# A change to a kernel

A Trainium2 kernel in Tile for eight cores. Each change is traced through the code before it is run; then its result is given, and at the end why.

## The inputs

From the reference program:

~~~python
D_MODEL = 2048
BATCH = 1
SEQ = 256
DEPTH = 1
HEAD_DIM = 64
N_Q_HEADS = 16
N_KV_HEADS = 4
Q_PER_KV = N_Q_HEADS // N_KV_HEADS
ATTN_WIDTH = N_Q_HEADS * HEAD_DIM
KV_WIDTH = N_KV_HEADS * HEAD_DIM
WINDOW = 128
BLOCK = 128
NUM_BUCKETS = 32
MAX_EXACT = NUM_BUCKETS // 2
MAX_DISTANCE = 128
CONV_CHANNELS = D_MODEL // 2
CONV_WIDTH = 31
D_FF = ((8 * D_MODEL + 3 * 256 - 1) // (3 * 256)) * 256
EPS = 1e-6
IN_SIZES = [ATTN_WIDTH, KV_WIDTH, KV_WIDTH, CONV_CHANNELS, CONV_CHANNELS, D_MODEL, D_MODEL]
IN_WIDTH = sum(IN_SIZES)
IN_SPLITS = [int(s) for s in np.cumsum(IN_SIZES)[:-1]]
N_MOD = 6
kernel_name = "hybrid_swa_sink_conformer_conv_gated_block"
_drawn_inputs = setup_float32
def setup_float32(seed: int = 0) -> dict:
    key = jax.random.key(0)
    ks = jax.random.split(key, 24)
    nrm = lambda k, shape, s: jax.random.normal(k, shape, jnp.float32) * s
    d = D_MODEL
    return {
        "x": nrm(ks[0], (BATCH, SEQ, d), 1.0),
        "c": nrm(ks[1], (BATCH, d), 1.0),
        "w_ada": nrm(ks[2], (DEPTH, d, N_MOD * d), 0.5 * d ** -0.5),
        "b_ada": nrm(ks[3], (DEPTH, N_MOD * d), 0.02),
        "norm_mix_g": 1.0 + nrm(ks[4], (DEPTH, d), 0.02),
        "w_in": nrm(ks[5], (DEPTH, d, IN_WIDTH), d ** -0.5),
        "q_norm_g": 1.0 + nrm(ks[6], (DEPTH, HEAD_DIM), 0.02),
        "k_norm_g": 1.0 + nrm(ks[7], (DEPTH, HEAD_DIM), 0.02),
        "attn_sinks": nrm(ks[8], (DEPTH, N_Q_HEADS), 0.5),
        "rel_bias": nrm(ks[9], (NUM_BUCKETS, N_Q_HEADS), 0.5),
        "w_attn_out": nrm(ks[10], (DEPTH, ATTN_WIDTH, d), ATTN_WIDTH ** -0.5),
        "conv_w": nrm(ks[11], (DEPTH, CONV_WIDTH, CONV_CHANNELS), CONV_WIDTH ** -0.5),
        "conv_b": nrm(ks[12], (DEPTH, CONV_CHANNELS), 0.02),
        "conv_ln_g": 1.0 + nrm(ks[13], (DEPTH, CONV_CHANNELS), 0.02),
        "conv_ln_b": nrm(ks[14], (DEPTH, CONV_CHANNELS), 0.02),
        "w_conv_out": nrm(ks[15], (DEPTH, CONV_CHANNELS, d), CONV_CHANNELS ** -0.5),
        "w_mix_out": nrm(ks[16], (DEPTH, d, d), d ** -0.5),
        "norm_ffn_g": 1.0 + nrm(ks[17], (DEPTH, d), 0.02),
        "w_ffn_in": nrm(ks[18], (DEPTH, d, 2 * D_FF), d ** -0.5),
        "w_ffn_out": nrm(ks[19], (DEPTH, D_FF, d), D_FF ** -0.5),
    }
def setup_float32(seed=0):
    import zlib
    import numpy as np
    out = dict(_drawn_inputs(seed))
    spreads = {}
    factors = {'b_ada': 2.994,
     'norm_mix_g': 8.0,
     'q_norm_g': 8.0,
     'k_norm_g': 8.0,
     'attn_sinks': 139.947,
     'rel_bias': 3.959,
     'conv_b': 8.0,
     'conv_ln_g': 29.52,
     'conv_ln_b': 30.882,
     'norm_ffn_g': 8.0}
    for name, (base, spread) in spreads.items():
        noise = np.random.default_rng([zlib.crc32(name.encode()), seed]).standard_normal(out[name].shape)
        drawn = base * np.exp(spread * noise) if base else spread * noise
        out[name] = __import__('jax').numpy.asarray(drawn.astype(out[name].dtype))
    for name, factor in factors.items():
        out[name] = (out[name] * factor).astype(out[name].dtype)
    return out
def setup_inputs():
    return {k: jnp.asarray(v).astype(jnp.bfloat16) for k, v in setup_float32(0).items()}
~~~

## The kernel

This version passes the check below.

~~~python
import math
import numpy as np
import ml_dtypes
import concourse.bass as bass
import concourse.tile as tile
from concourse import mybir
from concourse.kernels.custom_comms.operand import get_peer_info
from concourse.libnrt import PhysicalAddress
from concourse.replica_groups import get_cc_xor_peer_info, logical_to_physical_core_id
F32 = mybir.dt.float32
BF = mybir.dt.bfloat16
ACT = mybir.ActivationFunctionType
ALU = mybir.AluOpType
AX = mybir.AxisListType
ET = mybir.EngineType
D = 2048
NCORE = 8
FF = 5632
FS = FF // NCORE
EPS = 1e-6
ALL8 = ("core_a", "core_b", "hbm")
OWN = ("hbm", "core_a", "core_b")
NEG = -1e30
def input_shard_spec():
    last2 = (None, ALL8)
    own2, own3 = (None, OWN), (None, None, OWN)
    return {
        "x": (None, None, "hbm"),
        "norm_mix_g": own2,
        "norm_ffn_g": own2,
        "attn_sinks": last2,
        "rel_bias": last2,
        "conv_w": (None, None, ALL8),
        "conv_b": last2,
        "conv_ln_g": last2,
        "conv_ln_b": last2,
        "w_attn_out": own3,
        "w_conv_out": own3,
        "w_mix_out": own3,
        "w_ffn_out": own3,
    }
def block_of(r):
    return (r & 1) * 4 + (r >> 1)
def _buckets():
    n = np.arange(128)
    nf = np.maximum(n, 1).astype(np.float32)
    large = 16 + (np.log(nf / np.float32(16)) / np.float32(math.log(128 / 16)) * np.float32(16)).astype(np.int32)
    large = np.minimum(large, 31)
    return np.where(n < 16, n, large)
def _constants():
    ident = np.eye(128, dtype=np.float32)
    anti = ident[::-1]
    hot = np.zeros((128, 384), np.float32)
    bk = _buckets()
    for j in range(384):
        dist = 255 - j
        if 0 <= dist < 128:
            hot[bk[dist], j] = 1.0
        else:
            hot[32, j] = NEG
    return np.concatenate([ident, anti, hot], axis=1).astype(ml_dtypes.bfloat16)
def kernel(tc, ins, outs):
    nc = tc.nc
    out = outs[0]
    pe, dve, act, pool, sp = nc.tensor, nc.vector, nc.scalar, nc.gpsimd, nc.sync
    groups = [list(range(NCORE))]
    cbf = _constants()
    cbf_d = nc.inline_tensor(cbf, name="cbf")
    fscr = nc.dram_tensor("fscr", [2, 384], BF)
    with (
        tc.sbuf_pool(name="wp", bufs=1) as wp,
        tc.sbuf_pool(name="ap", bufs=1) as ap,
        tc.sbuf_pool(name="tp", bufs=2) as tp,
        tc.psum_pool(name="pp", bufs=6) as pp,
        tc.psum_pool(name="ps", bufs=2) as ps,
        tc.manual_schedule(engines={ET.PE, ET.Activation, ET.DVE, ET.SP, ET.Pool}),
    ):
        inflight = []
        depth = [4]
        def sp_after(ins_, prev, why):
            tc.add_manual_dep(
                ins_.ins, prev.ins.name,
                mybir.DependencyInfo(mybir.DependencyClass.Sync, mybir.DependencyReason.DATA),
                reason=why,
            )
        def stream(dst, src, after=None):
            ins_ = sp.dma_start(out=dst, in_=src)
            if after is not None:
                sp_after(ins_, after, "exchange first")
            if len(inflight) >= depth[0]:
                sp_after(ins_, inflight[-depth[0]], "stream depth")
            inflight.append(ins_)
        def kview(src, rows0, rows):
            return src[rows0:rows0 + rows, :].rearrange("(k p) c -> p k c", p=128)
        ada_off = {1: 0, 0: 8192, 2: 61440, 4: 69632, 3: 77824, 5: 69632}
        P1 = ap.tile([16, 128], BF, name="P1")
        PB = ap.tile([16, 128], BF, name="PB")
        P2 = ap.tile([34, 128], BF, name="P2")
        P3 = ap.tile([2, 128], BF, name="P3")
        xf = wp.tile([128, 2, 1024], BF, name="xf", offset=77824)
        xnT = wp.tile([128, 8, 256], BF, name="xnT", offset=61440)
        xsrc = ins["x"][0].rearrange("(t p) c -> t p c", p=128)
        act.dma_start(out=xf[:, 0, :], in_=xsrc[0])
        act.dma_start(out=xf[:, 1, :], in_=xsrc[1])
        act.dma_start(out=P1[0:16, :], in_=ins["c"].rearrange("o (k p) -> (o k) p", p=128))
        cb = ap.tile([128, 256], BF, name="cb")
        hotb = ap.tile([33, 384], BF, name="hotb")
        act.dma_start(out=cb[:, 0:128], in_=cbf_d[:, 0:128])
        pid = sp.partition_id()
        par = pid % 2
        own = par * 4 + pid // 2
        apar = act.partition_id() % 2
        vpar = dve.partition_id() % 2
        ppid = pool.partition_id()
        onesf = ap.tile([128, 128], F32, name="onesf")
        dve.memset(onesf[:], 1.0)
        mhalf = ap.tile([128, 8], F32, name="mhalf")
        dve.memset(mhalf[:], -0.5)
        rinvb = ap.tile([128, 257], F32, name="rinvb")
        dve.memset(rinvb[:], 1.0)
        zeros = ap.tile([128, 257], BF, name="zeros")
        dve.memset(zeros[:], 0.0)
        upad = ap.tile([128, 286], BF, name="upad")
        dve.memset(upad[:], 0.0)
        warm = ap.tile([128, 1], F32, name="warm")
        act.activation(warm[:], onesf[:, 0:1], ACT.Square)
        tg = ap.tile([128, 2, 512], F32, name="tg")
        st = ap.tile([128, 2, 2], F32, name="st")
        rb = ap.tile([33, 2], BF, name="rb")
        dve.memset(rb[32:33, :], 1.0)
        snk = ap.tile([128, 2], BF, name="snk")
        def late_params():
            pool.dma_start(out=hotb[:], in_=cbf_d[0:33, 256:640])
            pool.dma_start(out=cb[:, 128:256], in_=cbf_d[:, 128:256])
            pool.dma_start(out=rb[0:32, :], in_=ins["rel_bias"][:, :], allow_slow_non_contiguous=True)
            pool.dma_start(out=snk[:], in_=ins["attn_sinks"][0:1, :].to_broadcast([128, 2]))
        cf = ap.tile([128, 128], F32, name="cf")
        xs = ap.tile([128, 2, 256], BF, name="xs")
        wada = {s: wp.tile([128, 16, 256], BF, name=f"wada{s}", offset=ada_off[s]) for s in (1, 0)}
        ada_src = ins["w_ada"][0]
        def load_ada(s, k4s=range(4), after=None):
            for k4 in k4s:
                stream(wada[s][:, 4 * k4:4 * k4 + 4, :],
                       kview(ada_src[:, bass.ds(own * 256 + s * D, 256)], 512 * k4, 512), after=after)
                after = None
        wcab = wp.tile([128, 8, 2, 256], BF, name="wcab", offset=16384)
        wqkv = wp.tile([128, 8, 384], BF, name="wqkv", offset=24576)
        diag = wp.tile([128, 31, 128], BF, name="diag", offset=32768)
        wg = [wp.tile([128, 16, 256], BF, name=f"wg{i}", offset=45056 + 8192 * i) for i in range(2)]
        wco = wp.tile([128, 8, 256], BF, name="wco", offset=86016)
        wao = wp.tile([128, 8, 256], BF, name="wao", offset=90112)
        wmix = wp.tile([128, 16, 256], BF, name="wmix", offset=94208)
        win = ins["w_in"][0]
        load_ada(1)
        sp.dma_start(
            out=PB[0:12, :],
            in_=ins["b_ada"].rearrange("o (s d) -> (o s) d", s=6)[:, bass.ds(own * 256, 256)].rearrange("s (h p) -> s h p", p=128),
        )
        load_ada(0)
        pair = pid // 2
        def half_rows(h, r0, rows, col, ncol):
            base = par * 1024 if h == 0 else 1024 - par * 1024
            return win[bass.ds(base + r0, rows), :][:, bass.ds(col, ncol)].rearrange("(k p) c -> p k c", p=128)
        for k4 in range(2):
            for j, c0 in enumerate((1536, 2560)):
                stream(wcab[:, 4 * k4:4 * k4 + 4, j, :], half_rows(0, 512 * k4, 512, pair * 256 + c0, 256))
        for k4 in range(2):
            stream(wqkv[:, 4 * k4:4 * k4 + 4, 0:256], half_rows(0, 512 * k4, 512, pair * 256, 256))
        for j, c0 in enumerate((1024, 1280)):
            stream(wqkv[:, :, 256 + 64 * j:320 + 64 * j], half_rows(0, 0, 1024, pair * 64 + c0, 64))
        for i, c0 in enumerate((3584, 5632)):
            for k4 in range(4):
                stream(wg[i][:, 4 * k4:4 * k4 + 4, :], half_rows(k4 // 2, 512 * (k4 % 2), 512, own * 256 + c0, 256))
        def stream_mid():
            for s in (2, 4, 3):
                wada[s] = wp.tile([128, 16, 256], BF, name=f"wada{s}", offset=ada_off[s])
            for w, nm in ((wco, "w_conv_out"), (wao, "w_attn_out")):
                for k4 in range(2):
                    stream(w[:, 4 * k4:4 * k4 + 4, :], kview(ins[nm][0], 512 * k4, 512))
            load_ada(2)
            for k4 in range(4):
                stream(wmix[:, 4 * k4:4 * k4 + 4, :], kview(ins["w_mix_out"][0], 512 * k4, 512))
            load_ada(4)
            load_ada(3, (0, 1))
        def ffn_chunks(wfi_t, c0, cn):
            wfi = ins["w_ffn_in"][0]
            for k2 in range(8):
                for i in range(2):
                    yield (wfi_t[:, 2 * k2:2 * k2 + 2, i, c0:c0 + cn],
                           kview(wfi[:, bass.ds(pid * FS + (i * FF + c0), cn)], 256 * block_of(k2), 256))
        def feed(chunks, n, after=None):
            for _ in range(n):
                stream(*next(chunks), after=after)
                after = None
        def stream_ffn_out():
            wfo = wp.tile([128, 6, 8, 256], BF, name="wfo", offset=45056)
            wfo_src = ins["w_ffn_out"][0].rearrange("(r f) c -> f r c", r=8)
            def rows(j):
                for r4 in range(2):
                    stream(wfo[:, j, 4 * r4:4 * r4 + 4, :], wfo_src[128 * j:128 * j + 128, 4 * r4:4 * r4 + 4, :])
            for j in (0, 1, 2):
                rows(j)
            stream(wfo[0:64, 5, :, :], wfo_src[640:704, :, :])
            wada[5] = wp.tile([128, 16, 256], BF, name="wada5", offset=ada_off[5])
            load_ada(5)
            rows(3)
            rows(4)
            return wfo
        ab = ap.tile([128, 4], F32, name="ab")
        abp = ap.tile([128, 4, 4], F32, name="abp")
        ssum = ap.tile([128, 2], F32, name="ssum")
        srecv = ap.tile([128, 2], F32, name="srecv")
        crecv = ap.tile([128, 512], F32, name="crecv")
        qrecv = ap.tile([128, 2, 256], F32, name="qrecv")
        aball = ap.tile([128, 8, 4], F32, name="aball")
        h16 = [ap.tile([128, 8, 256], BF, name=f"h16{i}") for i in range(2)]
        sall = ap.tile([128, 8, 4], F32, name="sall")
        usend = ap.tile([128, 256], BF, name="usend")
        uall = ap.tile([128, 8, 256], BF, name="uall")
        asend = ap.tile([128, 256], BF, name="asend")
        aall = ap.tile([128, 8, 256], BF, name="aall")
        msend = [ap.tile([128, 2, 128], BF, name=f"msend{h}") for h in range(2)]
        mallb = ap.tile([128, 2, 8, 256], BF, name="mallb")
        mall = [mallb[:, t] for t in range(2)]
        x1send = [ap.tile([128, 2, 129 - t], BF, name=f"x1send{t}") for t in range(2)]
        x1all = [ap.tile([128, 8, 258 - 2 * t], BF, name=f"x1all{t}") for t in range(2)]
        r1col = ap.tile([128, 2], F32, name="r1col")
        r1all = ap.tile([128, 8, 2], F32, name="r1all")
        sqx = ap.tile([128, 2, 256], BF, name="sqx")
        onesb = ap.tile([128, 1], BF, name="onesb")
        gsend = [ap.tile([128, 384 if j == 3 else 256], BF, name=f"gsend{j}") for j in range(5)]
        g35 = mallb[:].rearrange("p t r f -> p (t r f)")[:, 0:3072].rearrange("p (r f) -> p r f", r=8)
        gall = [h16[0][:], h16[1][:], uall[:], g35, aall[:]]
        osend = [ap.tile([128, 256], BF, name=f"osend{t}") for t in range(2)]
        oall = [x1all[t][:].rearrange("p r f -> p (r f)")[:, 0:2048].rearrange("p (r f) -> p r f", r=8) for t in range(2)]
        identb = cb[:, 0:128]
        antib = cb[:, 128:256]
        identf = cf[:, :]
        dve.memset(onesb[:], 1.0)
        def rsqrt_pool(dst, src, n, nm):
            pool.tensor_tensor(dst, src, mhalf[:, 0:n], op=ALU.pow)
        shared = [aball[:], srecv[:], crecv[:], qrecv[:], h16[0][:], h16[1][:], sall[:], uall[:], aall[:], mallb[:], x1all[0][:], x1all[1][:],
                  r1all[:]]
        with tc.collective(replica_groups=groups, shared_outs=shared, sems=20) as cc:
            nsem = [0]
            def gather(o, i, pat):
                s = cc.sems[nsem[0]]
                nsem[0] += 1
                inc = cc.remote_dma_broadcast_einops(o, i, remote_sem=s, repeat=pat)
                cc.wait_inc(s, inc, acquire=[o])
            def swap(o, i):
                s = cc.sems[nsem[0]]
                nsem[0] += 1
                for arm in tc.SwitchCoreId([ET.Pool], n=128):
                    p = get_cc_xor_peer_info(arm.logical, 1)
                    cc.remote_dma(o, i, remote_sem=s, pid=p.peer_pid, routing_id=p.peer_routing_id, dma_engine_mask=p.peer_dma_mask)
                cc.wait_inc(s, 16, acquire=[o])
            def address(arm, r):
                lg = arm.logical - arm.logical % 8 + r
                return PhysicalAddress.from_phys(logical_to_physical_core_id(lg, 0), node_id=arm.pa.node_id)
            def collect(o, i):
                s = cc.sems[nsem[0]]
                nsem[0] += 1
                for arm in tc.SwitchCoreId([ET.Pool], n=128):
                    r = arm.logical % 8
                    root = address(arm, 0)
                    p = get_peer_info(arm.pa, root)
                    cc.remote_dma(o[:, block_of(r), :], i, remote_sem=s, pid=p.peer_pid, routing_id=p.peer_routing_id, dma_engine_mask=p.peer_dma_mask)
                    if r == 0:
                        inc = sum(bin(get_peer_info(address(arm, q), root).peer_dma_mask).count("1") for q in range(8))
                        cc.wait_inc(s, inc, acquire=[o])
            pool.dma_start(out=PB[12:14, :], in_=ins["norm_mix_g"].rearrange("o (k p) -> (o k) p", p=128))
            pool.dma_start(out=PB[14:16, :], in_=ins["norm_ffn_g"].rearrange("o (k p) -> (o k) p", p=128))
            pool.dma_start(out=P2[0:31, :], in_=ins["conv_w"][0])
            pool.dma_start(out=P2[31:32, :], in_=ins["conv_b"][:, :])
            pool.dma_start(out=P2[32:33, :], in_=ins["conv_ln_g"][:, :])
            pool.dma_start(out=P2[33:34, :], in_=ins["conv_ln_b"][:, :])
            ms = ap.tile([128, 2], F32, name="ms")
            rin = ap.tile([128, 2], F32, name="rin")
            PT = ap.tile([128, 68], F32, name="PT")
            th = ap.tile([128, 16], F32, name="th")
            cact = ap.tile([128, 16], BF, name="cact")
            convw = ap.tile([128, 31], F32, name="convw")
            lnh = ap.tile([128, 2], F32, name="lnh")
            def taps(eng, j0, j1):
                for j in range(j0, j1):
                    if eng is act:
                        act.activation(diag[:, j, :], identb, ACT.Copy, scale=convw[:, j:j + 1])
                    else:
                        eng.tensor_scalar(diag[:, j, :], identb, convw[:, j:j + 1], None, op0=ALU.mult)
            def row_stats(t):
                act.activation(tg[:, 0, :], xf[:, t, 0:512], ACT.Square, accum_out=st[:, t, 0:1])
                jd = tp.tile([128, 512], BF, name="junk", bufs=1)
                dve.scalar_tensor_tensor(jd[:], xf[:, t, 512:1024], 1.0, xf[:, t, 512:1024], op0=ALU.mult, op1=ALU.mult,
                                         accum_out=st[:, t, 1:2])
            def normalise(t):
                dve.tensor_scalar(xf[:, t, :], xf[:, t, :], rin[:, t:t + 1], None, op0=ALU.mult)
            def transpose_x(t):
                tq = pp.tile([128, 8, 128], BF, name="tq", tag="acc")
                for k in range(8):
                    pe.transpose(tq[:, k, :], xf[:, t, 128 * k:128 * k + 128], identb)
                dve.tensor_copy(xnT[:, 0:4, 128 * t:128 * t + 128], tq[:, 0:4, :])
                act.copy(xnT[:, 4:8, 128 * t:128 * t + 128], tq[:, 4:8, :])
            def heat(n):
                scratch = pp.tile([128, 256], F32, name="heat", tag="acc")
                for _ in range(n):
                    pe.matmul(scratch[:], zeros[:, 0:128], zeros[:, 0:256], start=True, stop=True)
            heat(16)
            def own_slice(t):
                pool.tensor_copy(xs[:, t, :], xf[:, t, bass.ds((ppid // 2) * 256, 256)])
            row_stats(0)
            row_stats(1)
            dve.tensor_tensor(ssum[:], st[:, :, 0], st[:, :, 1], op=ALU.add)
            swap(srecv[:], ssum[:])
            own_slice(0)
            own_slice(1)
            for i, nm in enumerate(("q_norm_g", "k_norm_g")):
                for h in range(2):
                    pool.dma_start(out=P3[i:i + 1, 64 * h:64 * h + 64], in_=ins[nm][:, :])
            ptp = ps.tile([128, 16], BF, name="ptp", tag="sm")
            pe.transpose(ptp[:], P1[:], identb[0:16, 0:16])
            dve.tensor_copy(PT[:, 0:16], ptp[:])
            heat(13)
            act.activation(th[:], PT[:, 0:16], ACT.Tanh, scale=0.5)
            dve.scalar_tensor_tensor(th[:], th[:], 1.0, PT[:, 0:16], op0=ALU.add, op1=ALU.mult)
            dve.tensor_scalar(cact[:], th[:], 0.5, None, op0=ALU.mult)
            dve.tensor_tensor(ms[:], ssum[:], srecv[:], op=ALU.add)
            dve.tensor_scalar(ms[:], ms[:], 1.0 / D, EPS, op0=ALU.mult, op1=ALU.add)
            rsqrt_pool(rin[:], ms[:], 2, "rin")
            def modulation(s, nm):
                pm = ps.tile([128, 2], F32, name=nm, tag="sm")
                for hf in range(2):
                    for k in range(16):
                        pe.matmul(pm[:, hf:hf + 1], wada[s][:, k, 128 * hf:128 * hf + 128], cact[:, k:k + 1],
                                  start=(k == 0), stop=(k == 15))
                return pm
            mods = ap.tile([128, 6, 2], F32, name="mods")
            def add_bias(s, pm):
                dve.tensor_tensor(mods[:, s, :], pm[:], PT[:, 16 + 2 * s:18 + 2 * s], op=ALU.add)
            def scale_of(dst, s, g0):
                dve.scalar_tensor_tensor(dst, mods[:, s, :], 1.0, PT[:, g0:g0 + 2], op0=ALU.add, op1=ALU.mult)
            pm1 = modulation(1, "pm1")
            ptb = ps.tile([128, 16], BF, name="ptb", tag="sm")
            pe.transpose(ptb[:], PB[:], identb[0:16, 0:16])
            dve.tensor_copy(PT[:, 16:32], ptb[:])
            add_bias(1, pm1)
            scale_of(ab[:, 0:2], 1, 28)
            heat(13)
            for t in range(2):
                normalise(t)
            pm0 = modulation(0, "pm0")
            dve.tensor_tensor(ab[:, 2:4], pm0[:], PT[:, 16:18], op=ALU.add)
            gather(aball[:], ab[:], "R p f -> S p R f")
            for t in range(2):
                transpose_x(t)
            ptp2 = ps.tile([128, 34], BF, name="ptpb", tag="sm")
            pe.transpose(ptp2[:], P2[:], identb[0:34, 0:34])
            dve.tensor_copy(PT[:, 32:66], ptp2[:])
            dve.tensor_scalar(convw[:], PT[:, 32:63], 0.5, None, op0=ALU.mult)
            dve.tensor_scalar(lnh[:], PT[:, 64:66], 0.5, None, op0=ALU.mult)
            taps(dve, 12, 16)
            heat(3)
            pwarm = pp.tile([128, 512], F32, name="pwarm", tag="acc")
            for i in range(6):
                pe.matmul(pwarm[:], zeros[:, 0:128], xnT[:, 0:2, :].rearrange("p k t -> p (k t)"), start=True, stop=True)
            def hT(k):
                return h16[k // 8][:, k % 8, :]
            dve.tensor_copy(abp[:].rearrange("p (o q) f -> p o q f", o=1),
                            aball[:].rearrange("p (q h) f -> p h q f", h=2)[:, bass.ds(vpar, 1), :, :])
            for k in range(8):
                sc_, sh_ = abp[:, k // 2, k % 2:k % 2 + 1], abp[:, k // 2, 2 + k % 2:3 + k % 2]
                if k % 3 == 2:
                    act.activation(hT(k), xnT[:, k, :], ACT.Identity, bias=sh_, scale=sc_)
                else:
                    dve.tensor_scalar(hT(k), xnT[:, k, :], sc_, sh_, op0=ALU.mult, op1=ALU.add)
            late_params()
            swap(h16[1][:].rearrange("p k t -> p (k t)"), h16[0][:].rearrange("p k t -> p (k t)"))
            taps(pool, 19, 25)
            taps(dve, 16, 19)
            taps(act, 4, 12)
            dve.tensor_copy(cf[:], identb)
            stream_mid()
            pc = [pp.tile([128, 2, 256], F32, name=f"pc{j}", tag="acc") for j in range(2)]
            for blk in range(2):
                for k in range(8):
                    for j in range(2):
                        pe.matmul(pc[j][:, blk, :], wcab[:, k, j, 128 * blk:128 * blk + 128], hT(k), start=(k == 0), stop=(k == 7))
            pb = ps.tile([2, 384], F32, name="pb", tag="sm")
            pe.matmul(pb[:], rb[:], hotb[:], start=True, stop=True)
            csend = tg[:, 0, :]
            act.copy(csend[:, 256:512], pc[1][:, bass.ds(1 - apar, 1), :].rearrange("p o f -> p (o f)"))
            dve.tensor_copy(csend[:, 0:256], pc[0][:, bass.ds(1 - vpar, 1), :].rearrange("p o f -> p (o f)"))
            swap(crecv[:], csend)
            brow = ap.tile([2, 384], BF, name="brow")
            dve.tensor_copy(brow[:], pb[:])
            pool.dma_start(out=fscr[:, :], in_=brow[:])
            bias = ap.tile([128, 2, 256], BF, name="bias")
            for h in range(2):
                v = fscr[h:h + 1, 0:1]
                toe = bass.AP(tensor=v.tensor, offset=v.offset, ap=[[1, 128], [1, 256]])
                pool.dma_start(out=bias[:, h, :], in_=toe)
            taps(pool, 25, 31)
            pq = [pp.tile([128, 384], F32, name=f"pq{t}", tag="acc") for t in range(2)]
            qsend = tg[:, 1, :].rearrange("p (t f) -> p t f", t=2)
            qs = ap.tile([128, 2, 256], F32, name="qs")
            for t in range(2):
                for k in range(8):
                    pe.matmul(pq[t][:], hT(k)[:, 128 * t:128 * t + 128], wqkv[:, k, :], start=(k == 0), stop=(k == 7))
                act.copy(qsend[:, t, 0:128], pq[t][:, bass.ds(128 - apar * 128, 128)])
                act.copy(qsend[:, t, 128:256], pq[t][:, 256:384])
            swap(qrecv[:].rearrange("p t f -> p (t f)"), tg[:, 1, :])
            def qkv_sum(t):
                dve.tensor_tensor(qs[:, t, 0:128], pq[t][:, bass.ds(vpar * 128, 128)], qrecv[:, t, 0:128], op=ALU.add)
                dve.tensor_tensor(qs[:, t, 128:256], pq[t][:, 256:384], qrecv[:, t, 128:256], op=ALU.add)
            ptq = ps.tile([128, 2], BF, name="ptq", tag="sm")
            pe.transpose(ptq[:], P3[:], identb[0:2, 0:2])
            dve.tensor_copy(PT[:, 66:68], ptq[:])
            qg = ap.tile([128, 1], F32, name="qg")
            dve.tensor_scalar(qg[:], PT[:, 66:67], 0.125, None, op0=ALU.mult)
            kg = PT[:, 67:68]
            snf = ap.tile([128, 2], F32, name="snf")
            dve.tensor_copy(snf[:], snk[:])
            nsnf = ap.tile([128, 2], F32, name="nsnf")
            dve.tensor_scalar(nsnf[:], snk[:], -1.0, None, op0=ALU.mult)
            xTp = ps.tile([128, 2, 256], BF, name="xTp", tag="sm")
            for kk in range(2):
                for t in range(2):
                    pe.transpose(xTp[:, kk, 128 * t:128 * t + 128], xs[:, t, 128 * kk:128 * kk + 128], identb)
            xT = ap.tile([128, 2, 256], F32, name="xT")
            act.copy(xT[:], xTp[:])
            pg = [pp.tile([128, 512], F32, name=f"pg{i}", tag="acc") for i in range(2)]
            def gate(i, q0, q1):
                for kk, k in [(q // 16, q % 16) for q in range(q0, q1)]:
                    pe.matmul(pg[i][:, 256 * kk:256 * kk + 256], wg[i][:, k, 128 * kk:128 * kk + 128], hT(k),
                              start=(k == 0), stop=(k == 15))
            def gate_tanh(i):
                act.activation(tg[:, i, :], pg[i][:], ACT.Tanh, scale=0.5)
            gate(0, 0, 12)
            cs = [ap.tile([128, 256], F32, name=f"cs{j}") for j in range(2)]
            for j in (1, 0):
                dve.tensor_tensor(cs[j][:], pc[j][:, bass.ds(vpar, 1), :].rearrange("p o f -> p (o f)"),
                                  crecv[:, 256 * j:256 * j + 256], op=ALU.add)
            tb = tp.tile([128, 256], F32, name="tb")
            act.activation(tb[:], cs[1][:], ACT.Tanh, scale=0.5)
            dve.scalar_tensor_tensor(upad[:, 30:286], tb[:], 1.0, cs[0][:], op0=ALU.add, op1=ALU.mult)
            pv = pp.tile([128, 256], F32, name="pv", tag="acc")
            acc = ap.tile([128, 256], F32, name="cacc")
            dve.tensor_scalar(acc[:], upad[:, 0:256], convw[:, 0:1], PT[:, 63:64], op0=ALU.mult, op1=ALU.add)
            for j in range(1, 4):
                dve.scalar_tensor_tensor(acc[:], upad[:, j:j + 256], convw[:, j:j + 1], acc[:], op0=ALU.mult, op1=ALU.add)
            for j in range(4, 31):
                pe.matmul(pv[:], diag[:, j, :], upad[:, j:j + 256], start=(j == 4), stop=(j == 30))
            wfi_t = wp.tile([128, 16, 2, 704], BF, name="wfi", offset=0)
            wfi1 = ffn_chunks(wfi_t, 0, 384)
            wfi2 = ffn_chunks(wfi_t, 384, 320)
            vb = ap.tile([128, 2, 64], BF, name="vb")
            ssq = ap.tile([128, 2, 3], F32, name="ssq")
            rq = ap.tile([128, 2, 3], F32, name="rq")
            qk = []
            def qk_stats(t):
                sq = tp.tile([128, 192], F32, name="sq")
                act.activation(sq[:], qs[:, t, 0:192], ACT.Square)
                dve.tensor_reduce(ssq[:, t, :], sq[:].rearrange("p (g d) -> p g d", d=64), axis=AX.X, op=ALU.add)
                dve.tensor_scalar(ssq[:, t, :], ssq[:, t, :], 1.0 / 64, EPS, op0=ALU.mult, op1=ALU.add)
                rsqrt_pool(rq[:, t, :], ssq[:, t, :], 3, "rq")
                act.copy(vb[:, t, :], qs[:, t, 192:256])
            def qk_scale(t):
                q_ = tp.tile([128, 256], F32, name="qk")
                dve.tensor_tensor(q_[:, 0:128].rearrange("p (h d) -> p h d", d=64), qs[:, t, 0:128].rearrange("p (h d) -> p h d", d=64),
                                  rq[:, t, 0:2].rearrange("p (h o) -> p h o", o=1).to_broadcast([128, 2, 64]), op=ALU.mult)
                dve.tensor_scalar(q_[:, 128:192], qs[:, t, 128:192], rq[:, t, 2:3], None, op0=ALU.mult)
                act.activation(q_[:, 192:256], qs[:, t, 128:192], ACT.Copy, scale=rq[:, t, 2:3])
                qk.append(q_)
            qkv_sum(0)
            qk_stats(0)
            qkv_sum(1)
            vs = ap.tile([128, 256], F32, name="vs")
            dve.tensor_tensor(vs[:], pv[:], acc[:], op=ALU.add)
            vsb = ap.tile([128, 512], BF, name="vsb")
            dve.tensor_copy(vsb[:, 0:256], vs[:])
            act.activation(vsb[:, 256:512], vs[:], ACT.Square)
            gate(0, 12, 17)
            pst = ps.tile([128, 4], F32, name="pst", tag="sm")
            for i in range(4):
                pe.matmul(pst[:, i:i + 1], vsb[:, 128 * i:128 * i + 128], onesb[:], start=True, stop=True)
            scol = ap.tile([128, 4], F32, name="scol")
            dve.tensor_copy(scol[:], pst[:])
            gather(sall[:], scol[:], "R p f -> S p R f")
            qk_stats(1)
            gate(0, 17, 32)
            qk_scale(0)
            qk_scale(1)
            qkT = []
            for i, gn_ in ((1, kg), (0, qg[:])):
                pt = ps.tile([128, 256], F32, name="pqk", tag="sm")
                for t in range(2):
                    pe.transpose(pt[:, 128 * t:128 * t + 128], qk[t][:, 128 * i:128 * i + 128], identf)
                d_ = ap.tile([128, 256], F32, name=f"qkT{i}")
                if i == 1:
                    act.activation(d_[:], pt[:], ACT.Copy, scale=gn_)
                else:
                    dve.tensor_scalar(d_[:], pt[:], gn_, None, op0=ALU.mult)
                qkT.append(d_)
            kT, qT = qkT
            gate_tanh(0)
            gate(1, 0, 4)
            lcol = ap.tile([128, 4], F32, name="lcol")
            dve.tensor_reduce(lcol[:], sall[:].rearrange("p r f -> p f r"), axis=AX.X, op=ALU.add)
            dve.tensor_scalar(lcol[:], lcol[:], 1.0 / 1024, None, op0=ALU.mult)
            lv = ap.tile([128, 4], F32, name="lv")
            dve.tensor_tensor(lv[:, 0:2], lcol[:, 0:2], lcol[:, 0:2], op=ALU.mult)
            dve.tensor_tensor(lv[:, 0:2], lcol[:, 2:4], lv[:, 0:2], op=ALU.subtract)
            dve.tensor_scalar(lv[:, 0:2], lv[:, 0:2], 0.0, EPS, op0=ALU.max, op1=ALU.add)
            lr = ap.tile([128, 4], F32, name="lr")
            rsqrt_pool(lr[:, 0:2], lv[:, 0:2], 2, "lr")
            sc = []
            for b in range(2):
                nk = 128 * (b + 1)
                s_ = [pp.tile([128, 256], F32, name=f"sc{b}{h}", tag="acc") for h in range(2)]
                for h in range(2):
                    pe.matmul(s_[h][:, 0:nk], qT[64 * h:64 * h + 64, 128 * b:128 * b + 128], kT[64 * h:64 * h + 64, 0:nk],
                              start=True, stop=False)
                for h in range(2):
                    pe.matmul(s_[h][:, 0:nk], antib, bias[:, h, 256 - nk:256], start=False, stop=True)
                sc.append(s_)
            mx = ap.tile([128, 5, 4], F32, name="mx")
            pr, prb, prT = {}, {}, {}
            def softmax_exp(b):
                nk = 128 * (b + 1)
                u2 = slice(2 * b, 2 * b + 2)
                for h in range(2):
                    dve.tensor_reduce(mx[:, 0, 2 * b + h:2 * b + h + 1], sc[b][h][:, 0:nk], axis=AX.X, op=ALU.max)
                dve.scalar_tensor_tensor(mx[:, 1, u2], mx[:, 0, u2], -1.0, nsnf[:], op0=ALU.mult, op1=ALU.min)
                dve.tensor_tensor(mx[:, 2, u2], mx[:, 1, u2], snf[:], op=ALU.add)
                for h in range(2):
                    pr[b, h] = tp.tile([128, 256], F32, name="pr", bufs=4)
                    act.activation(pr[b, h][:, 0:nk], sc[b][h][:, 0:nk], ACT.Exp, bias=mx[:, 1, 2 * b + h:2 * b + h + 1],
                                   accum_out=mx[:, 3, 2 * b + h:2 * b + h + 1])
                act.activation(mx[:, 4, u2], mx[:, 2, u2], ACT.Exp)
            def softmax_scale(b):
                nk = 128 * (b + 1)
                u2 = slice(2 * b, 2 * b + 2)
                dve.tensor_tensor(mx[:, 3, u2], mx[:, 3, u2], mx[:, 4, u2], op=ALU.add)
                dve.reciprocal(mx[:, 0, u2], mx[:, 3, u2])
                for h in range(2):
                    prb[b, h] = tp.tile([128, 256], BF, name="prb", bufs=4)
                    dve.tensor_scalar(prb[b, h][:, 0:nk], pr[b, h][:, 0:nk], mx[:, 0, 2 * b + h:2 * b + h + 1], None, op0=ALU.mult)
            def prob_transpose(b):
                ptp2 = ps.tile([128, 2, 256], BF, name="ptp2", tag="sm")
                for h in range(2):
                    for i in range(b + 1):
                        pe.transpose(ptp2[:, h, 128 * i:128 * i + 128], prb[b, h][:, 128 * i:128 * i + 128], identb)
                prT[b] = tp.tile([128, 2, 256], BF, name="prT")
                dve.tensor_copy(prT[b][:, :, 0:128 * (b + 1)], ptp2[:, :, 0:128 * (b + 1)])
            softmax_exp(0)
            dve.scalar_tensor_tensor(lr[:, 2:4], lcol[:, 0:2], -1.0, lr[:, 0:2], op0=ALU.mult, op1=ALU.mult)
            pln = ps.tile([128, 512], F32, name="pln", tag="sm")
            for i in range(4):
                pe.matmul(pln[:, 128 * i:128 * i + 128], lr[:, i:i + 1].to_broadcast([128, 128]), identf, start=True, stop=True)
            gate(1, 4, 17)
            softmax_exp(1)
            z = ap.tile([128, 256], F32, name="z")
            dve.tensor_tensor(z[:], vs[:], pln[:, 0:256], op=ALU.mult)
            dve.tensor_tensor(z[:], z[:], pln[:, 256:512], op=ALU.add)
            tz = ap.tile([128, 256], F32, name="tz")
            zb = ap.tile([128, 256], F32, name="zb")
            act.activation(tz[:], z[:], ACT.Tanh, bias=lnh[:, 1:2], scale=lnh[:, 0:1])
            act.activation(zb[:], z[:], ACT.Identity, bias=lnh[:, 1:2], scale=lnh[:, 0:1])
            softmax_scale(0)
            prob_transpose(0)
            dve.scalar_tensor_tensor(usend[:], tz[:], 1.0, zb[:], op0=ALU.add, op1=ALU.mult)
            gather(uall[:], usend[:], "R p f -> S p R f")
            softmax_scale(1)
            gate(1, 17, 28)
            prob_transpose(1)
            gate(1, 28, 32)
            pa = pp.tile([128, 256], F32, name="pa", tag="acc")
            for b in range(2):
                for i in range(b + 1):
                    for h in range(2):
                        pe.matmul(pa[64 * h:64 * h + 64, 128 * b:128 * b + 128], vb[:, i, :], prT[b][:, h, 128 * i:128 * i + 128],
                                  start=(i == 0), stop=(i == b))
            last = act.copy(asend[:], pa[:])
            gather(aall[:], asend[:], "R p f -> S p R f")
            gate_tanh(1)
            load_ada(3, (2, 3), after=last)
            feed(wfi1, 4)
            tgr = tg[:].rearrange("p i (k t) -> p i k t", t=256)
            py = [pp.tile([128, 2, 2, 128], F32, name="py", tag="acc") for t in range(2)]
            mc = []
            def project(i, t, w, src):
                ts = slice(128 * t, 128 * t + 128)
                for kk in range(2):
                    for r in range(8):
                        pe.matmul(py[t][:, i, kk, :], w[:, r, 128 * kk:128 * kk + 128], src[:, r, ts], start=(r == 0), stop=(r == 7))
            for t in range(2):
                project(0, t, wco, uall)
                mc.append(tp.tile([128, 2, 128], F32, name="mc"))
                dve.scalar_tensor_tensor(mc[t][:], tgr[:, 1, :, 128 * t:128 * t + 128], 1.0, py[t][:, 0, :, :], op0=ALU.add, op1=ALU.mult)
            for t in range(2):
                project(1, t, wao, aall)
                mt = tp.tile([128, 2, 128], F32, name="mt")
                for kk in range(2):
                    dve.scalar_tensor_tensor(mt[:, kk, :], tgr[:, 0, kk, 128 * t:128 * t + 128], 1.0, py[t][:, 1, kk, :],
                                             op0=ALU.add, op1=ALU.mult)
                    last = dve.tensor_tensor(msend[t][:, kk, :], mt[:, kk, :], mc[t][:, kk, :], op=ALU.add)
                gather(mall[t], msend[t][:].rearrange("p k f -> p (k f)"), "R p f -> S p R f")
                feed(wfi1, (0, 3)[t], after=last)
            add_bias(2, modulation(2, "pm2"))
            gt2 = ap.tile([128, 2], F32, name="gt2")
            dve.tensor_scalar(gt2[:], mods[:, 2, :], 0.5, None, op0=ALU.mult)
            add_bias(4, modulation(4, "pm4"))
            Af = ap.tile([128, 2], F32, name="Af")
            scale_of(Af[:], 4, 30)
            gA = ap.tile([128, 2], F32, name="gA")
            dve.tensor_tensor(gA[:], gt2[:], Af[:], op=ALU.mult)
            xTA = ap.tile([128, 2, 256], F32, name="xTA")
            for kk in range(2):
                act.activation(xTA[:, kk, :], xT[:, kk, :], ACT.Copy, scale=Af[:, kk:kk + 1])
            add_bias(3, modulation(3, "pm3"))
            dve.tensor_copy(x1send[0][:, :, 0:1], mods[:, 3, :].rearrange("p (k o) -> p k o", o=1))
            x1 = ap.tile([128, 2, 256], F32, name="x1")
            x1n = ap.tile([128, 2, 256], F32, name="x1n")
            pm = []
            def mix(t):
                p_ = pp.tile([128, 2, 128], F32, name="pmix", tag="acc")
                ts = slice(128 * t, 128 * t + 128)
                for kk in range(2):
                    for k in range(16):
                        pe.matmul(p_[:, kk, :], wmix[:, 2 * block_of(k // 2) + k % 2, 128 * kk:128 * kk + 128], mall[t][:, k // 2, 128 * (k % 2):128 * (k % 2) + 128],
                                  start=(k == 0), stop=(k == 15))
                for kk in range(2):
                    last = dve.scalar_tensor_tensor(x1send[t][:, kk, 1 - t:129 - t], p_[:, kk, :], gA[:, kk:kk + 1], xTA[:, kk, ts],
                                                    op0=ALU.mult, op1=ALU.add)
                gather(x1all[t][:], x1send[t][:].rearrange("p k f -> p (k f)"), "R p f -> S p R f")
                pm.append(p_)
                feed(wfi1, (1, 8)[t], after=last)
            def residual(t):
                ts = slice(128 * t, 128 * t + 128)
                for kk in range(2):
                    dve.scalar_tensor_tensor(x1[:, kk, ts], pm[t][:, kk, :], gt2[:, kk:kk + 1], xT[:, kk, ts], op0=ALU.mult, op1=ALU.add)
                act.activation(sqx[:, :, ts], x1[:, :, ts], ACT.Square)
            def residual_rows(t):
                px = ps.tile([128, 256], F32, name="px", tag="sm")
                for kk in range(2):
                    pe.transpose(px[:, 128 * kk:128 * kk + 128], x1[:, kk, 128 * t:128 * t + 128], identf)
                act.copy(x1n[:, t, :], px[:])
            mix(0)
            residual(0)
            mix(1)
            residual_rows(0)
            residual(1)
            gtb = ap.tile([128, 256], F32, name="gtb")
            def final_gate():
                pgt = ps.tile([128, 256], F32, name="pgt", tag="sm")
                for kk in range(2):
                    pe.matmul(pgt[:, 128 * kk:128 * kk + 128], mods[:, 5, kk:kk + 1].to_broadcast([128, 128]), identf, start=True, stop=True)
                dve.tensor_copy(gtb[:], pgt[:])
            depth[0] = 5
            feed(wfi2, 16)
            depth[0] = 4
            wfo = stream_ffn_out()
            def second_norm():
                pr1 = ps.tile([128, 2], F32, name="pr1", tag="sm")
                for hf in range(2):
                    for kk in range(2):
                        pe.matmul(pr1[:, hf:hf + 1], sqx[:, kk, 128 * hf:128 * hf + 128], onesb[:], start=(kk == 0), stop=(kk == 1))
                dve.tensor_copy(r1col[:], pr1[:])
                gather(r1all[:], r1col[:], "R p f -> S p R f")
            def second_norm_scale():
                r1c = ap.tile([128, 4], F32, name="r1c")
                dve.tensor_reduce(r1c[:, 0:2], r1all[:].rearrange("p r f -> p f r"), axis=AX.X, op=ALU.add)
                dve.tensor_scalar(r1c[:, 0:2], r1c[:, 0:2], 1.0 / D, EPS, op0=ALU.mult, op1=ALU.add)
                rsqrt_pool(r1c[:, 2:4], r1c[:, 0:2], 2, "r1c")
                prb_ = ps.tile([128, 256], F32, name="prb_", tag="sm")
                for hf in range(2):
                    pe.matmul(prb_[:, 128 * hf:128 * hf + 128], r1c[:, 2 + hf:3 + hf].to_broadcast([128, 128]), identf, start=True, stop=True)
                dve.tensor_copy(rinvb[:, 1:257], prb_[:])
            def scaled(p_):
                n_ = tp.tile([128, 258], F32, name="fn", bufs=4)
                dve.tensor_tensor(n_[:, 0:257], p_[:], rinvb[:], op=ALU.mult)
                return n_
            def activate(j, gn, un, n):
                sg = tp.tile([128, 256], F32, name="sg")
                act.activation(sg[0:n, :], gn[0:n, 1:257], ACT.Silu, bias=gn[0:n, 0:1])
                if j == 5:
                    for t in range(2):
                        dve.scalar_tensor_tensor(gsend[3][64 * t:64 * t + 64, 256:384], un[64:128, 1 + 128 * t:129 + 128 * t], un[64:128, 0:1],
                                                 sg[0:64, 128 * t:128 * t + 128], op0=ALU.add, op1=ALU.mult)
                    return
                dve.scalar_tensor_tensor(gsend[j][:, 0:256], un[:, 1:257], un[:, 0:1], sg[:], op0=ALU.add, op1=ALU.mult)
                gather(gall[j], gsend[j][:], "R p f -> S p R f")
            def ffn_group(js):
                acc = {}
                for j in js:
                    for i in range(2 if j < 5 else 1):
                        acc[j, i] = pp.tile([128, 257], F32, name="pf", tag="acc")
                def mm(j, i, t, k):
                    kk = k % 2
                    w_ = 129 - t
                    cs_ = slice(129 * t, 129 * t + w_)
                    rhs = x1all[t][:, k // 2, w_ * kk:w_ * kk + w_]
                    start, stop = k == 0 and js[0] > 0, k == 15 and (t == 1 or js[0] > 0)
                    if j < 5:
                        pe.matmul(acc[j, i][:, cs_], wfi_t[:, k, i, 128 * j:128 * j + 128], rhs, start=start, stop=stop)
                    else:
                        for q in range(2):
                            pe.matmul(acc[j, 0][64 * q:64 * q + 64, cs_], wfi_t[:, k, q, 640:704], rhs, start=start, stop=stop)
                def tile_mms(t, ks):
                    for k in ks:
                        for j, i in acc:
                            if j < 5:
                                mm(j, i, t, k)
                if js[0] == 0:
                    for a_ in acc.values():
                        pe.matmul(a_[:], zeros[:, 0:128], zeros[:], start=True, stop=False)
                    tile_mms(0, range(0, 5))
                    second_norm()
                    residual_rows(1)
                    tile_mms(0, range(5, 8))
                    tile_mms(1, range(0, 8))
                    second_norm_scale()
                    tile_mms(0, range(8, 16))
                else:
                    tile_mms(0, range(16))
                for j in js:
                    if j == 5:
                        for k in range(16):
                            mm(j, 0, 0, k)
                    for i in range(2 if j < 5 else 1):
                        for k in range(8 if js[0] == 0 else 0, 16):
                            mm(j, i, 1, k)
                    if j < 5:
                        gn = scaled(acc[j, 0])
                        un = scaled(acc[j, 1])
                        activate(j, gn, un, 128)
                    else:
                        gn = scaled(acc[j, 0])
                        activate(j, gn, gn, 64)
            ffn_group((0, 1, 2))
            ffn_group((5, 3, 4))
            act.copy(wfo[64:128, 5, :, :], wfo[0:64, 5, :, :])
            po = [pp.tile([128, 256], F32, name=f"po{t}", tag="acc") for t in range(2)]
            def out_mm(t, js):
                for j in js:
                    for r in range(8):
                        pe.matmul(po[t][:], gall[j][:, r, 128 * t:128 * t + 128], wfo[:, j, r, :],
                                  start=(j == 0 and r == 0), stop=(j == 4 and r == 7))
            out_mm(0, (0, 1, 2))
            out_mm(1, (0, 1, 2))
            for r in range(8):
                for t in range(2):
                    pe.matmul(po[t][:], g35[64 * t:64 * t + 64, r, 256:384],
                              wfo[64 * t:64 * t + 64, 5, r, :], start=False, stop=False)
            add_bias(5, modulation(5, "pm5"))
            out_mm(0, (3,))
            final_gate()
            out_mm(0, (4,))
            def fin(t):
                fe = tp.tile([128, 256], F32, name="fe")
                dve.tensor_tensor(fe[:], po[t][:], gtb[:], op=ALU.mult)
                dve.tensor_tensor(osend[t][:], fe[:], x1n[:, t, :], op=ALU.add)
                collect(oall[t], osend[t][:])
            fin(0)
            out_mm(1, (3, 4))
            fin(1)
        with tc.If(pid == 0):
            for t in range(2):
                sp.dma_start(out=out[0, 128 * t:128 * t + 128, :], in_=oall[t].rearrange("p r f -> p (r f)"))
~~~

## The check

Each version is built for the chip and then run in the instruction-level simulator with its race detector on. The run must end, and the outputs must be finite and agree with the reference within bounds. A version can fail by a data race, a semaphore race, a deadlock, NaN or inf, wrong values, a read of memory that it has not written, or a refusal by the build. The simulator fills memory that was never written with NaN and refuses most reads of bytes that still belong to an earlier tile. Tile gives a tile its slot at its first write; tiles of one tag take their slots in the order in which the code first writes them, while other ready work may be reordered; a deadlock over slots is found when the kernel is built. The race detector takes semaphore waits and drains, with what follows from them, as order. Queue order serves between TensorE's matmuls and transposes, except in the row-tile case below; on another engine it does not order a compute instruction's write after an earlier compute instruction's read, whatever the distance. It also counts as data races, when nothing orders them, two engines on one PSUM bank and 32-partition quadrant, reads included; two matmuls from different row tiles of one tiling mode into one bank and quadrant; and two Pool instructions in which different Q7 cores both read or both write the same 16 partitions, the cores being counted from each operand's start partition. A wait on an engine's compute instruction covers its earlier compute instructions. Most reads of SBUF or PSUM bytes last written under another tensor's name are refused, padding included.

## Change 1, to the kernel above

~~~diff
--- before.py
+++ after.py
@@ -181,7 +181,7 @@
             for k4 in range(4):
                 stream(wmix[:, 4 * k4:4 * k4 + 4, :], kview(ins["w_mix_out"][0], 512 * k4, 512))
             load_ada(4)
-            load_ada(3, (0, 1))
+            load_ada(3, (0,))
         def ffn_chunks(wfi_t, c0, cn):
             wfi = ins["w_ffn_in"][0]
             for k2 in range(8):
@@ -583,8 +583,11 @@
             last = act.copy(asend[:], pa[:])
             gather(aall[:], asend[:], "R p f -> S p R f")
             gate_tanh(1)
-            load_ada(3, (2, 3), after=last)
-            feed(wfi1, 4)
+            load_ada(3, (1, 2, 3), after=last)
+            feed(wfi1, 3)
+            add_bias(2, modulation(2, "pm2"))
+            gt2 = ap.tile([128, 2], F32, name="gt2")
+            dve.tensor_scalar(gt2[:], mods[:, 2, :], 0.5, None, op0=ALU.mult)
             tgr = tg[:].rearrange("p i (k t) -> p i k t", t=256)
             py = [pp.tile([128, 2, 2, 128], F32, name="py", tag="acc") for t in range(2)]
             mc = []
@@ -606,9 +609,6 @@
                     last = dve.tensor_tensor(msend[t][:, kk, :], mt[:, kk, :], mc[t][:, kk, :], op=ALU.add)
                 gather(mall[t], msend[t][:].rearrange("p k f -> p (k f)"), "R p f -> S p R f")
                 feed(wfi1, (0, 3)[t], after=last)
-            add_bias(2, modulation(2, "pm2"))
-            gt2 = ap.tile([128, 2], F32, name="gt2")
-            dve.tensor_scalar(gt2[:], mods[:, 2, :], 0.5, None, op0=ALU.mult)
             add_bias(4, modulation(4, "pm4"))
             Af = ap.tile([128, 2], F32, name="Af")
             scale_of(Af[:], 4, 30)
@@ -619,6 +619,7 @@
                 act.activation(xTA[:, kk, :], xT[:, kk, :], ACT.Copy, scale=Af[:, kk:kk + 1])
             add_bias(3, modulation(3, "pm3"))
             dve.tensor_copy(x1send[0][:, :, 0:1], mods[:, 3, :].rearrange("p (k o) -> p k o", o=1))
+            heat(6)
             x1 = ap.tile([128, 2, 256], F32, name="x1")
             x1n = ap.tile([128, 2, 256], F32, name="x1n")
             pm = []
~~~

### Trace

1. The diff in order.
 - `stream_mid`: `load_ada(3, (0, 1))` becomes `load_ada(3, (0,))`, touching `wada[3]` rows 4–7.
 - After `gate_tanh(1)`: `load_ada(3, (2, 3), after=last)` becomes `(1, 2, 3)`.
 - Same place: `feed(wfi1, 4)` becomes `feed(wfi1, 3)`, touching the generator for `wfi_t` columns 0–383.
 - `add_bias(2, modulation(2, "pm2"))` and `gt2` move ahead of `py`: tag "sm", `mods[:, 2, :]`, `wada[2]`.
 - The old copy of those three lines is removed.
 - `heat(6)` is added before `x1`: one new "acc" tile.

2. Is `wada3` still complete? Its quarter `k4` covers rows 4·k4 to 4·k4+3. Trip 0 comes from `stream_mid`, and trips 1, 2 and 3 follow after `last`. All 16 rows are written once, before `modulation(3, "pm3")` reads them. The `after` edge falls on quarter 1, whose producer is `act.copy(asend[:], pa[:])`. That copy depends on attention, not on `wada3`, so no cycle arises.

3. Does the stream depth still work? `if len(inflight) >= depth[0]` makes each stream wait on `inflight[-depth[0]]`, an earlier SP DMA. Every such edge points backwards.

4. Does moving `pm2` disturb tag "sm"? Around it the sequence is `pln`, `ptp2` (b=0), `ptp2` (b=1), `pm2`, `pm4`, `pm3`. No "sm" tile is written between the old and new places, since `py` is "acc", so the order is unchanged. `wada[2]`, at 61440–69631, was streamed in `stream_mid`; `cact` and `PT[:, 20:22]` are early. `gt2` is written on DVE before `gA` and `residual` read it. This closes.

5. Does `heat(6)` fit? It reads `zeros`, written by the early `dve.memset`, and writes a [128, 256] fp32 tile of 1 KiB, within one bank. The "acc" order near it is `pa`, `py`, `py`, heat, `pmix`, `pmix`, with six slots. Earlier tiles such as `pg0` and the `sc` tiles have had their last readers issued before it. The later six `pf` tiles need the `pmix` slots, which `residual(1)` frees with no dependence on `pf`. No slot cycle appears. Start and stop are both True, and nothing reads the scratch result.

6. Does the generator `wfi1` still drain? `ffn_chunks` runs `for k2 in range(8)` and `for i in range(2)`, giving 16 chunks. Old feeds were 4, then `(0, 3)[t]` giving 0 and 3, then `(1, 8)[t]` giving 1 and 8: 4+0+3+1+8 = 16. New feeds are 3+0+3+1+8 = 15. Chunk 0 is (k2=0, i=0), chunk 7 is (k2=3, i=1), and the last issued, chunk 14, is (k2=7, i=0). Chunk 15, (k2=7, i=1), is never taken: `wfi_t[:, 14:16, 1, 0:384]` receives no DMA.

7. Could another line write those bytes? `feed(wfi2, 16)` drains its own generator, with `c0=384, cn=320`, hence columns 384–703 only. No other line writes `wfi_t`. The row pitch is 704·2 = 1408 bytes, so the missing spans are 29·1408 = 40832 to 41599 and 31·1408 = 43648 to 44415. At offset 32768, `diag` takes 31·256 = 7936 bytes and ends at 40704. `wg[0]` begins at 45056. No printed tile occupied these spans in between, so the bytes were written by nobody.

8. Are they read? `ffn_group((0, 1, 2))` creates `acc[j, 1]` for j = 0, 1, 2. `tile_mms(0, range(8, 16))` reaches k = 14 and calls `pe.matmul(acc[j, i][:, cs_], wfi_t[:, k, i, 128 * j:128 * j + 128], rhs, ...)` with i = 1 and columns 0–383. This is exactly the unwritten span. k = 15 repeats it, and the t = 1 loop reads both again. Group (5, 3, 4) uses columns from 384 up, filled by `wfi2`.

9. Forecast. Steps 2 to 5 leave no earlier fault. Steps 6 to 8 give a certain one on every schedule: the stationary operand at k = 14, i = 1 was never written. The matmul's read comes first; NaN in `acc[j, 1]` and the outputs would be its consequence. The read of unwritten memory therefore ranks first, with NaN as the alternative label.

Verdict before the run: it reads memory that it has not written, or goes out of bounds (chance of passing: 2 in 100).

### Result

The version read memory that it had not written, or went out of bounds.

~~~text
concourse.bass_interp.WorkerFailure: Worker process crashed during simulation: 1 (exit code 1), 2 (exit code 1), 3 (exit code 1), 5 (exit code 1), 6 (exit code 1), 7 (exit code 1), 8 (exit code 1)
Worker 1 raised RuntimeError: Attempt to read data for sbuf tensor wfi_1134 (id: 92) accessed memory that's uninitialized
(The other workers' errors are in this exception's `raised`, and on stderr.)
~~~

## Why change 1 failed

Another version passed the same check. Against the failing version:

~~~diff
--- before.py
+++ after.py
@@ -635,7 +635,7 @@
                                                     op0=ALU.mult, op1=ALU.add)
                 gather(x1all[t][:], x1send[t][:].rearrange("p k f -> p (k f)"), "R p f -> S p R f")
                 pm.append(p_)
-                feed(wfi1, (1, 8)[t], after=last)
+                feed(wfi1, (1, 9)[t], after=last)
             def residual(t):
                 ts = slice(128 * t, 128 * t + 128)
                 for kk in range(2):
~~~

`ffn_chunks` yields two chunks for each of eight `k2` values, 16 in all. Before the change the `wfi1` feeds were `feed(wfi1, 4)`, then `(0, 3)[t]`, then `(1, 8)[t]`: 4+0+3+1+8 = 16. The change cut the first to 3 and left the others, so only 15 are issued. The one left out is k2=7, i=1, so `wfi_t[:, 14:16, 1, 0:384]` gets no DMA; `wfi2` fills only columns 384 to 703.

`ffn_group((0, 1, 2))` still reads those columns as the stationary operand for `acc[j, 1]`. By the code's order the first such read is likely j=0, k=14 in `tile_mms(0, range(8, 16))`. The message names only the tensor, `wfi_1134`, not the instruction or the bytes. The deciding rule comes from the check: bytes never written may as a rule not be read as a matmul's stationary operand.

The repair, `feed(wfi1, (1, 9)[t], after=last)`, takes the sixteenth chunk: 3+0+3+1+9 = 16. The missing weights are really loaded, so it is a cure and does not merely silence the check.

A chip would be harmed too, though this was not run: by the code, those matmuls would multiply whatever SBUF held in place of part of the FFN input weights.

The trace in hindsight. The forecast was right. Steps 6 to 8 decided it: the count of 15 against 16, the absence of another writer, and the read at k=14, i=1.

Step 4 holds: between the new and old places the only PSUM tiles are the two `py`, of tag "acc", so the order of the "sm" tiles is unchanged.

No step's conclusion is false. Step 5 is loose in one detail: `residual(1)` reads only `pm[1]`, and the slot of `pm[0]` is freed after `residual(0)`; neither depends on `pf`, so its conclusion holds.

The result settles the doubt about NaN: the read itself was refused. The passing version keeps the moved `modulation(2, "pm2")` and `heat(6)`.

To carry over. When a change alters how many chunks one call takes from a shared generator of loads, add up all the takes against what the generator yields, and check whether any later read covers the chunks left over.
